# A change to a kernel

A Trainium2 kernel in raw Bass. Each change is traced through the code before it is run; then its result is given, and at the end why.

## The inputs

From the reference program:

~~~python
D_MODEL = 1024
BATCH = 1
SEQ = 1024
DEPTH = 1
DEC_BATCH = 8
DEC_SEQ = 4
PAST_LEN = 256
PAGE_SIZE = 128
HEAD_DIM = 64
W_FOX = D_MODEL // 4
W_NSA = D_MODEL // 4
W_HG = D_MODEL // 2
H_FOX = W_FOX // HEAD_DIM
H_NSA = W_NSA // HEAD_DIM
DK_HG = 128
DV_HG = 128
H_HG = W_HG // DV_HG
N_NSA_BRANCH_KV = 6
P_IN = 3 * W_FOX + H_FOX + W_NSA + N_NSA_BRANCH_KV * HEAD_DIM + 3 * H_NSA + 2 * H_HG * DK_HG + 2 * W_HG
Q_BLOCK = 128
FOX_FGATE_BIAS = 4.0
CMP_LEN = 32
CMP_STRIDE = 16
CMP_HIDDEN = 128
SLC_LEN = 64
SLC_TOPN = 16
N_LOCAL_FORCED = 2
WINDOW = 512
N_BUCKETS = 32
MAX_DIST = 128
HG_CHUNK = 64
N_EXPERTS = 16
N_GROUPS = 4
E_PER_GROUP = N_EXPERTS // N_GROUPS
TOPK = 2
D_EXPERT = 256
ALPHA = (2 * DEPTH) ** 0.25
BETA = (8 * DEPTH) ** -0.25
EPS = 1e-5
NEG = -1e30
BIG = 1e30
TINY = 1e-30
F32 = jnp.float32
kernel_name = 'hybrid_fox_nsa_hgrn2_grouped_moe_step'
~~~

The reference program's inputs, by name, type and shape:

~~~text
x_prompt: float32 [1, 1024, 1024]
x_sample: float32 [8, 4, 1024]
cache_fox_kv: float32 [1, 20, 128, 2, 4, 64]
cache_fox_logf: float32 [1, 20, 128, 4]
cache_nsa_kv: float32 [1, 20, 128, 4, 64]
state_nsa_win: float32 [1, 8, 256, 2, 64]
state_hgrn: float32 [1, 8, 4, 128, 128]
page_table: int32 [8, 2]
ln_in_g: float32 [1024]
ln_in_b: float32 [1024]
w_in: float32 [1, 1024, 3472]
b_in: float32 [1, 3472]
hg_lb_logits: float32 [1, 512]
hg_norm_g: float32 [1, 128]
nsa_cmp_w1: float32 [1, 2, 32, 64, 128]
nsa_cmp_w2: float32 [1, 2, 128, 64]
nsa_cmp_pe: float32 [1, 2, 32, 64]
rel_bias_table: float32 [32, 4]
w_out: float32 [1, 1024, 1024]
ln1_g: float32 [1, 1024]
ln1_b: float32 [1, 1024]
router_w: float32 [1024, 16]
router_bias: float32 [16]
exp_w1: float32 [1, 16, 1024, 256]
exp_w3: float32 [1, 16, 1024, 256]
exp_w2: float32 [1, 16, 256, 1024]
ln2_g: float32 [1, 1024]
ln2_b: float32 [1, 1024]
~~~

## The kernel

This version passes the check below. Parts that the changes do not touch are left out, as marked.

~~~python
import math
from contextlib import ExitStack
import numpy as np
import concourse.bass as bass
from concourse import mybir
F32 = mybir.dt.float32
I32 = mybir.dt.int32
ALU = mybir.AluOpType
ACT = mybir.ActivationFunctionType
AXX = mybir.AxisListType.X
P = 128
D = 1024
NC = D // P
SEQ = 1024
DB, DS = 8, 4
NS = DB * DS
NTOK = SEQ + NS
NT = 9
PAST, PAGE = 256, 128
NP = PAST // PAGE
H, HD = 4, 64
WIN, NCMP, NCMPS = 512, 63, 15
NE, FE = 16, 256
TILES = NE + (2 * NTOK - NE) // P
SLOTS = TILES * P
ALPHA = 2 ** 0.25
EPS = 1e-5
MASKED = -1e30
FLOOR = -1e29
TINY = 1e-30
LEVELS = (64, 32, 16, 8, 4, 2, 1)
CHUNKS = ((0, 512), (512, 512), (1024, 32))
FQ, FK, FV, FF, NQ, NKV, NG, HQ, HF, HI, HG = 0, 256, 512, 768, 772, 1028, 1412, 1424, 1936, 2448, 2960
P_IN = 3472
SLCW, WINW = 1151, 767
STRIPW = SLCW + WINW
SK = PAST + NS
SKC = SK + NCMPS
def rows(t):
    return P if t < 8 else NS
def bucket(n):
    return n if n < 16 else min(31, 16 + int(np.float32(math.log(n / 16)) / math.log(8) * 16 + 1e-6))
CONST = {}
def shape_constants():
    parts, at = [], 0
    def put(name, a):
        nonlocal at
        full = np.zeros((P, a.shape[1]), np.float32)
        full[:a.shape[0]] = a
        CONST[name] = (at, a.shape[1])
        parts.append(full)
        at += a.shape[1]
# ... lines 53 to 82 left out
    put("steps", np.tile(np.arange(NT) * float(P), (P, 1)))
    put("tiles", np.tile(np.arange(TILES) * 1.0, (P, 1)))
    put("token", (np.arange(NT)[None, :] * P + i[:, None] < NTOK))
    put("iota16", np.tile(np.arange(16) - 99.0, (P, 1)))
# ... lines 87 to 101 left out
CW = sum(w for _, w in CONST.values())
class Events:
    def __init__(self, nc, ctx, known):
        self.nc, self.ctx, self.known = nc, ctx, known
        self.sems, self.count, self.at = {}, {}, {}
    def sem(self, name):
        if name not in self.sems:
            self.sems[name] = self.ctx.enter_context(self.nc.semaphore(name))
            self.count[name] = 0
        return self.sems[name]
    def add(self, key, n, events):
        s = self.sem(key)
        self.count[key] += n
        for x in events:
            self.at[x] = (key, self.count[key])
        return s, n
class Engine:
    def __init__(self, ev, e, name):
        self.ev, self.e, self.name, self.jobs = ev, e, name, {}
    def stage(self, name):
        self.key = f"{name}_by_{self.name}"
    def at(self, event):
        key, n = self.ev.known[event] if self.ev.known else ("counting", 1)
        return self.ev.sem(key), n
    def own(self):
        return self.ev.sem(self.last), self.ev.count[self.last]
    def done(self, *events):
        self.last = self.key
        return self.ev.add(self.key, 1, events)
    def moved(self, key, event=None):
        return self.ev.add(key, 16, [event or key])
    def free(self, ring):
        n = self.jobs.get(ring, -1) + 1
        return self.at(("drained", ring, n - 4) if n >= 4 else "consts_in")
    def bank(self, ring):
        n = self.jobs[ring] = self.jobs.get(ring, -1) + 1
        return self.banks[ring][n % 4]
    def filled(self, ring, *events):
        return self.done(("filled", ring, self.jobs[ring]), *events)
    def full(self, ring):
        return self.at(("filled", ring, self.jobs.get(ring, -1) + 1))
    def job(self, ring):
        return self.bank(ring)
    def drained(self, ring, *events):
        return self.done(("drained", ring, self.jobs[ring]), *events)
def build(nc, t_in, t_out, known):
    ctx = ExitStack()
    with ctx:
        return program(nc, ctx, t_in, t_out, known)
def program(nc, ctx, I, O_, known):
    ev = Events(nc, ctx, known)
    arena = ctx.enter_context(nc.sbuf_tensor("arena", [P, 53200], F32))
    banks = {r: [ctx.enter_context(nc.psum_tensor(f"{r}{n}", [P, 512], F32))[:, :] for n in range(4)] for r in ("vec", "act")}
    x_spill = nc.dram_tensor("x_spill", (P, NT * D), F32, kind="Internal").ap()
    strip_rows = nc.dram_tensor("strip_rows", (H, P, STRIPW), F32, kind="Internal").ap()
    class Zone:
        def __init__(self, at):
            self.at = at
        def take(self, n, *shape, dt=F32):
            a = arena[:, self.at:self.at + n]
            self.at += n
            assert self.at <= 53200, self.at
            if dt is not F32:
                a = a.bitcast(dt)
            if len(shape) == 1:
                a = a.rearrange("p (a b) -> p a b", a=shape[0])
            if len(shape) == 2:
                a = a.rearrange("p (a b c) -> p a b c", a=shape[0], b=shape[1])
            return a
    def skew(base, offset, *dims):
        return bass.AP(base.tensor, base.offset + offset, [list(base.ap[0])] + [list(d) for d in dims])
    z = Zone(0)
    consts = z.take(CW)
    C = {n: consts[:, a:a + w] for n, (a, w) in CONST.items()}
    ident, ones = C["ident"], C["ones"]
# ... lines 177 to 182 left out
    oTh = z.take(4 * NTOK, 4)
    body = z.at
    top = 53200 - (8 * 512 + 32 * P + 2 * P + P + 2 + 240 + 240 + 64 + 64 + 2 * P)
    z = Zone(top)
    OT = z.take(8 * 512, 8)
    w1c, w2 = z.take(32 * P, 32), z.take(2 * P, 2)
    pe_sb, pc = z.take(P), z.take(2)
    gx, gu, KC, VC = z.take(240), z.take(240), z.take(64), z.take(64)
    w2d = z.take(2 * P)
    X1 = Zone(body).take(NT * D, NT)
    tail = 53200 - 2 * 4096 - NC * NTOK
    z = Zone(tail)
    xT = z.take(NC * NTOK, NC)
    W = [z.take(4096, NC) for _ in range(2)]
    z = Zone(body)
    V, b_v, lvmask, reset, bcol = z.take(NT * 512, NT), z.take(512), z.take(1024, 8, dt=I32), z.take(NTOK), z.take(20)
    hz, hk, hb, hq, hy, hs, qe, ke = (z.take(NTOK) for _ in range(8))
    lev = [z.take(NTOK) for _ in range(2)]
    AT, ATs, Sall, KeT = z.take(SEQ, 8), z.take(NS), z.take(9 * P, 9), z.take(9 * P, 9)
    S0, VM, ebl = z.take(DB * P, DB), z.take(DB * P, DB), z.take(16)
    oraw = hz
    assert z.at <= tail, (z.at, tail)
    z = Zone(body)
    QT = z.take(H * SEQ, H)
    fkv, nkvg = z.take(8 * 512, 8), z.take(8 * 400, 8)
# ... lines 208 to 210 left out
    small = z.take(4 * 16, 4)
    KT, kcvc = z.take(4 * SEQ, 4), z.take(NTOK)
    strip_s, strip_w, negc, foxdiag = z.take(1024), z.take(640), z.take(1024), z.take(SEQ, 8)
    zs = Zone(z.at)
    S = [z.take(1024) for _ in range(4)]
    PT = [z.take(1024, 8) for _ in range(2)]
    assert z.at <= top, (z.at, top)
    onehot, strip_tmp = zs.take(STRIPW), zs.take(STRIPW)
    z = Zone(body)
    oTa = z.take(4 * NTOK, 4)
    Fc, Nc, Wc = z.take(DB * NP * 512, DB, NP), z.take(DB * NP * 256, DB, NP), z.take(DB * NP * P, DB, NP)
    LFc, LFr, LFn = z.take(DB * NP * H, DB, NP), z.take(NP * P, NP), z.take(P)
    FKT, KVT, T1 = z.take(2 * DB * PAST, 2, DB), z.take(DB * PAST, DB), z.take(DB * PAST, DB)
    KTn = z.take(4 * NS, 4)
    QS, QSall, QN, QNall = z.take(2 * DB * P, 2, DB), z.take(2 * P, 2), z.take(DB * P, DB), z.take(P)
    tabX, TX, s_bias, f_bias = z.take(H), z.take(P), z.take(SKC), z.take(SK)
    zl = Zone(CW)
    Ss = [zl.take(SK) for _ in range(4)]
    PTs = [z.take(3 * P, 3) for _ in range(4)]
    KCs, VCs = z.take(120), z.take(DB * 64, DB)
    sg, sm, ss, gsel = z.take(12), z.take(8), z.take(8), z.take(4)
    pt_sb = z.take(16, dt=I32)
    assert z.at <= top, (z.at, top)
    z = Zone(body + 4 * NTOK)
    X, x1T = z.take(NT * D, NT), z.take(NC * NTOK, NC)
    Wo = Zone(z.at).take(NC * D, NC)
    Wgu, Wd = z.take(2 * NC * 512, 2 * NC), z.take(2 * 2 * D, 4)
    gathered = Zone(z.at - 12288).take(8 * D, 8)
    zr = Zone(z.at)
    rs, rb, rm, r1, r2, slot = (zr.take(NT * NE, NT) for _ in range(6))
    rbias, rg, rgm, rt1, rt2, rw = zr.take(NE), zr.take(NT * 4, NT), zr.take(NT * 4, NT), zr.take(NT), zr.take(NT), zr.take(NC * NE, NC)
    csum, cnt, ntl, cum, rcmp = zr.take(10 * NE, 10), zr.take(NE), zr.take(NE), zr.take(NE), zr.take(TILES * NE, TILES)
    ek, change, flip, par = zr.take(TILES), zr.take(TILES), zr.take(TILES), zr.take(TILES)
    c12, s12 = zr.take(2 * NT, 2), zr.take(2 * NT, 2)
    s_int, ek_int, change_int, par_int = zr.take(2 * NT, 2, dt=I32), zr.take(TILES, dt=I32), zr.take(TILES, dt=I32), zr.take(TILES, dt=I32)
    zx = Zone(zr.at)
    hid, hT = [zx.take(FE) for _ in range(2)], [zx.take(2 * P, 2) for _ in range(2)]
    eb = [zx.take(FE) for _ in range(2)]
    xg = [zx.take(D, NC) for _ in range(2)]
    zy = Zone(body + 4 * NTOK + NT * D)
    xgT = [zy.take(D, NC) for _ in range(2)]
    ysb = [zy.take(D, 2) for _ in range(2)]
    w_blocks = [[(0, HI, 512)]]
    for h in range(H):
        w_blocks.append([(0, HQ + h * P, P), (P, HF + h * P, P), (2 * P, HG + h * P, P)])
    w_blocks.append([x for h in range(H) for x in ((h * P, FQ + h * HD, HD), (h * P + HD, NQ + h * HD, HD))])
    w_blocks.append([(0, FK, 512)])
    w_blocks.append([(0, NKV, 396), (396, FF, 4)])
    w_view = I["w_in"][0].rearrange("(c p) n -> p c n", p=P)
    UNITS = [(h, kind, i) for h in range(H) for i in range(8) for kind in ("fox", "slc", "win", "cmp")]
    def unit_keys(kind, i):
        if kind == "cmp":
            return 0, min(8 * i + 7, NCMP), 1
        first = max(0, i - 4) if kind == "win" else 0
        return first * P, (i + 1 - first) * P, i + 1 - first
    def transpose_rings(u, nb):
        return [("act", "vec")[(u + j) % 2] for j in range((nb + 3) // 4)]
    xt_bank, ht_bank = (banks["act"][0], banks["vec"][0]), banks["act"][1]
    gu_bank, dn_bank = (banks["vec"][1], banks["vec"][2]), (banks["act"][2], banks["vec"][3])
    msem = {n: ctx.enter_context(nc.semaphore(f"moe_{n}")) for n in
            ("x0_loaded", "x1_loaded", "w0_loaded", "w1_loaded", "xt_filled", "xt_by_act", "xt_by_vec", "gu_filled", "exp_done",
             "silu_steps", "hidden_done", "ht_filled", "ht_done", "dn_filled", "y_by_act", "y_by_vec", "y0_stored", "y1_stored")}
    x_rows = nc.dram_tensor("x_rows", (SLOTS, D), F32, kind="Internal").ap()
    y_rows = nc.dram_tensor("y_rows", (SLOTS, D), F32, kind="Internal").ap()
    block = ctx.enter_context(nc.Block())
    def bcast(src, n):
        return bass.AP(src.tensor, src.offset, [[0, P], [1, n]])
    def after(k, n):
        return not isinstance(k, int) or k >= n
    def load_tile(e, k, b):
        at = bass.ds(k, 1)
        e.dma_start(xg[b], x_rows[bass.ds(k * P, P)].rearrange("p (c n) -> p c n", c=NC)).then_inc(msem[f"x{b}_loaded"], 16)
        expert = e.value_load(ek_int[0:1, at], min_val=0, max_val=NE - 1)
        half = e.value_load(par_int[0:1, at], min_val=0, max_val=1)
        fresh = e.value_load(change_int[0:1, at], min_val=0, max_val=1)
        return expert, half, fresh
    def load_expert(e, b, expert, half, fresh):
        one = bass.ds(expert, 1)
        for dst, src in ((Wgu[:, bass.ds(half * NC, NC), 0:FE], I["exp_w1"]), (Wgu[:, bass.ds(half * NC, NC), FE:], I["exp_w3"]),
                         (Wd[:, bass.ds(half * 2, 2), :], I["exp_w2"])):
            e.dma_start(dst, src[0, one].rearrange("e (c p) f -> p (e c) f", p=P), cond=fresh).then_inc(msem[f"w{b}_loaded"], 16)
    @block.sync
    def _(e):
        E = Engine(ev, e, "sync")
        xp, xs = I["x_prompt"][0], I["x_sample"].rearrange("b t d -> (b t) d")
        for t in range(NT):
            e.dma_start(X1[:rows(t), t, :], xp[t * P:(t + 1) * P] if t < 8 else xs).then_inc(*E.moved(f"x{t}_in"))
        e.dma_start(ln_g, bcast(I["ln_in_g"], D)).then_inc(*E.moved("ln_in"))
        e.dma_start(ln_b, bcast(I["ln_in_b"], D)).then_inc(*E.moved("ln_in"))
        e.dma_start(consts, I["consts"]).then_inc(*E.moved("consts_in"))
        def load_w(k):
            if k >= 2:
                e.wait_ge(*E.at(("w_in used", k - 2)))
            for a, c, n in w_blocks[k]:
                e.dma_start(W[k % 2][:, :, a:a + n], w_view[:, :, c:c + n]).then_inc(*E.moved(f"w{k % 2}_in", ("w_in", k)))
        load_w(0)
        load_w(1)
        e.wait_ge(*E.at("x transposed pe"))
# ... lines 309 to 340 left out
        for h in range(H):
            if h:
                e.wait_ge(*E.at(("strips used", h - 1)))
            at = strip_rows.offset + h * P * STRIPW
            e.dma_start(strip_s, bass.AP(strip_rows.tensor, at + 127, [[STRIPW - 1, P], [1, 1024]])).then_inc(*E.moved("strip_in", ("strips", h)))
            e.dma_start(strip_w, bass.AP(strip_rows.tensor, at + SLCW + 127, [[STRIPW - 1, P], [1, 640]])).then_inc(*E.moved("strip_in", ("strips", h)))
        e.wait_ge(*E.at("prompt attention done"))
        e.wait_ge(*E.at("kv_out"))
# ... lines 349 to 352 left out
        kvp = I["cache_fox_kv"][0].rearrange("n p k h d -> n p (k h d)")
        nkp = I["cache_nsa_kv"][0].rearrange("n p k d -> n p (k d)")
        lfp = I["cache_fox_logf"][0]
        for n in range(DB * NP):
            page = e.value_load(pt_sb[0:1, n:n + 1], min_val=0, max_val=kvp.shape[0] - 1)
            bb, jj = n // NP, n % NP
            e.dma_start(Fc[:, bb, jj, :], kvp[bass.ds(page, 1)].rearrange("a p x -> p (a x)")).then_inc(*E.moved("cache_in"))
            e.dma_start(Nc[:, bb, jj, :], nkp[bass.ds(page, 1)].rearrange("a p x -> p (a x)")).then_inc(*E.moved("cache_in"))
            e.dma_start(LFc[:, bb, jj, :], lfp[bass.ds(page, 1)].rearrange("a p x -> p (a x)")).then_inc(*E.moved("cache_in"))
        for bb in range(DB):
            e.dma_start(Wc[:, bb], I["state_nsa_win"][0, bb].rearrange("(j p) k d -> p j (k d)", p=P)).then_inc(*E.moved("cache_in"))
        e.wait_ge(*E.at("sample attention done"))
        for t in range(NT):
            e.dma_start(X[:rows(t), t, :], x_spill[:rows(t), t * D:(t + 1) * D]).then_inc(*E.moved("xres_in"))
        e.dma_start(Wo, I["w_out"][0].rearrange("(c p) n -> p c n", p=P)).then_inc(*E.moved("wo_in"))
        e.dma_start(ln_g, bcast(I["ln1_g"][0], D)).then_inc(*E.moved("ln1_in"))
        e.dma_start(ln_b, bcast(I["ln1_b"][0], D)).then_inc(*E.moved("ln1_in"))
        e.wait_ge(*E.at("projected out"))
        e.dma_start(rw, I["router_w"].rearrange("(c p) n -> p c n", p=P)).then_inc(*E.moved("router_in"))
        e.dma_start(rbias, bcast(I["router_bias"], NE)).then_inc(*E.moved("router_in"))
        e.wait_ge(*E.at("x1 normalised"))
        e.dma_start(ln_g, bcast(I["ln2_g"][0], D)).then_inc(*E.moved("ln2_in"))
        e.dma_start(ln_b, bcast(I["ln2_b"][0], D)).then_inc(*E.moved("ln2_in"))
        e.wait_ge(*E.at("router done"))
        e.wait_ge(*E.at("rows scattered"))
        for k in range(2):
            load_expert(e, k, *load_tile(e, k, k))
        with e.Fori(1, TILES // 2) as i:
            for b in range(2):
                e.wait_ge(msem["xt_filled"], 4 * i + 2 * b - 2)
                regs = load_tile(e, 2 * i + b, b)
                e.wait_ge(msem["dn_filled"], 4 * i + 2 * b - 2)
                load_expert(e, b, *regs)
        yp, ys = O_["y_prompt"][0], O_["y_sample"].rearrange("b t d -> (b t) d")
        for t in range(NT):
            e.wait_ge(*E.at(("y normalised", t)))
            e.dma_start(yp[t * P:(t + 1) * P] if t < 8 else ys, X[:rows(t), t, :]).then_inc(*E.moved("y_out"))
        e.wait_ge(*E.at("y_out"))
    @block.tensor
    def _(e):
        E = Engine(ev, e, "tensor")
        E.banks = banks
        mm = e.matmul
        E.stage("p1")
        e.wait_ge(*E.at("consts_in"))
        for t in range(NT):
            e.wait_ge(*E.at(("x normal", t)))
            r = rows(t)
            for half in range(2):
                ring = "act" if half else "vec"
                e.wait_ge(*E.free(ring))
                bk = E.bank(ring)
                for c in range(4):
                    last = e.transpose(bk[:, c * P:c * P + r], X1[:r, t, (4 * half + c) * P:(4 * half + c + 1) * P], ident[:r, :r])
                last.then_inc(*E.filled(ring, "x transposed pe"))
        def channel_major(k, m, col, ring):
            for a, n in CHUNKS:
                e.wait_ge(*E.free(ring))
                bk = E.bank(ring)
                for c in range(NC):
                    last = mm(bk[:, 0:n], W[k % 2][:, c, col:col + P], xT[:, c, a:a + n], start=c == 0, stop=c == NC - 1)
                last.then_inc(*E.filled(ring, ("w_in used", k)))
        def token_major(k, width, ring):
            for t in range(NT):
                r = rows(t)
                e.wait_ge(*E.free(ring))
                bk = E.bank(ring)
                for c in range(NC):
                    last = mm(bk[:r, 0:width], xT[:, c, t * P:t * P + r], W[k % 2][:, c, 0:width], start=c == 0, stop=c == NC - 1)
                last.then_inc(*E.filled(ring, ("w_in used", k)))
        e.wait_ge(*E.at("xT by vec"))
# ... lines 424 to 426 left out
        def hgrn_project(h):
            e.wait_ge(*E.at(("w_in", 1 + h)))
            for m in range(3):
                channel_major(1 + h, m, m * P, "act")
        hgrn_project(0)
        for h in range(H):
# ... lines 433 to 491 left out
            for a, n in CHUNKS:
                e.wait_ge(*E.free("act"))
                bk = E.bank("act")
                mm(bk[:, 0:n], ones, lev[0][:, a:a + n], start=True, stop=True).then_inc(*E.filled("act", ("sums", h)))
            if h < H - 1:
                hgrn_project(h + 1)
# ... lines 498 to 547 left out
        def decay_rows(h):
            for g in range(2):
                e.wait_ge(*E.free("vec"))
                bk = E.bank("vec")
                for c in range(4):
                    lf = LF[:, 4 * g + c, h:h + 1].to_broadcast([P, P])
                    last = mm(bk[:, c * P:(c + 1) * P], lf, C["negtri"], start=True, stop=True)
                last.then_inc(*E.filled("vec"))
        def scores(u):
            h, kind, i = UNITS[u]
            first, L, nb = unit_keys(kind, i)
            s = slice(0, 64) if kind == "fox" else slice(64, 128)
            q = QT[s, h, i * P:(i + 1) * P]
            for a in range(0, L, 512):
                n = min(512, L - a)
                k = {"fox": KT[0:64, h], "slc": KT[64:128, 0], "win": KT[64:128, 1], "cmp": KC[64:128]}[kind]
                e.wait_ge(*E.free("vec"))
                bk = E.bank("vec")
                mm(bk[:, 0:n], q, k[:, first + a:first + a + n], start=True, stop=True).then_inc(*E.filled("vec"))
        def transposes(u):
            h, kind, i = UNITS[u]
            _, L, nb = unit_keys(kind, i)
            e.wait_ge(*E.at(("probs", u)))
            for j, ring in enumerate(transpose_rings(u, nb)):
                e.wait_ge(*E.free(ring))
                bk = E.bank(ring)
                for c in range(min(4, nb - 4 * j)):
                    n = min(P, L)
                    last = e.transpose(bk[:n, c * P:(c + 1) * P], S[u % 4][:, (4 * j + c) * P:(4 * j + c) * P + n], ident)
                last.then_inc(*E.filled(ring))
# ... lines 578 to 730 left out
        for t in range(NT):
            r = rows(t)
            for half in range(2):
                e.wait_ge(*E.free("vec"))
                bk = E.bank("vec")
                for c in range(NC):
                    src = oTa[:, c, :] if c < 4 else oTh[:, c - 4, :]
                    last = mm(bk[:r], src[:, t * P:t * P + r], Wo[:, c, half * 512:(half + 1) * 512], start=c == 0, stop=c == NC - 1)
                last.then_inc(*E.filled("vec", "projected out"))
        for t in range(NT):
            e.wait_ge(*E.at(("x1", t)))
            r = rows(t)
            for half in range(2):
                ring = "act" if half else "vec"
                e.wait_ge(*E.free(ring))
                bk = E.bank(ring)
                for c in range(4):
                    last = e.transpose(bk[:, c * P:c * P + r], X[:r, t, (4 * half + c) * P:(4 * half + c + 1) * P], ident[:r, :r])
                last.then_inc(*E.filled(ring, ("x1 read", t)))
        e.wait_ge(*E.at("x1T by act"))
# ... lines 751 to 754 left out
        for t in range(NT):
            r = rows(t)
            for c in range(NC):
                last = mm(bk[:r, t * NE:(t + 1) * NE], x1T[:, c, t * P:t * P + r], rw[:, c, :], start=c == 0, stop=c == NC - 1)
        last.then_inc(*E.filled("vec"))
        e.wait_ge(*E.at("choices"))
        e.wait_ge(*E.free("vec"))
        bk = E.bank("vec")
        for t in range(NT):
            o = slice(t * NE, (t + 1) * NE)
            mm(bk[:, o], C["before"], rm[:, t, :], start=True, stop=False)
            mm(bk[:, o], ones, csum[:, t, :], start=False, stop=True)
        mm(bk[:, NT * NE:(NT + 1) * NE], ones, csum[:, NT, :], start=True, stop=True).then_inc(*E.filled("vec"))
        e.wait_ge(*E.at("router done"))
        def turn_rows(k, b):
            e.wait_ge(msem[f"x{b}_loaded"], 8 * k - 8 * b + 16)
            if after(k, 1):
                e.wait_ge(msem["xt_by_act"], k)
                e.wait_ge(msem["xt_by_vec"], k)
            for half in range(2):
                for c in range(4):
                    last = e.transpose(xt_bank[half][:, c * P:(c + 1) * P], xg[b][:, 4 * half + c, :], ident)
                last.then_inc(msem["xt_filled"], 1)
        def turn_hidden(k, b):
            e.wait_ge(msem["hidden_done"], k + 2)
            e.wait_ge(msem["ht_done"], k + 1)
            e.transpose(ht_bank[:, 0:P], hid[b][:, 0:P], ident)
            e.transpose(ht_bank[:, P:2 * P], hid[b][:, P:2 * P], ident).then_inc(msem["ht_filled"], 1)
        def gate_up(k, b):
            half = e.value_load(par_int[0:1, bass.ds(k, 1)], min_val=0, max_val=1)
            e.wait_ge(msem["xt_by_act"], k + 1)
            e.wait_ge(msem["xt_by_vec"], k + 1)
            e.wait_ge(msem[f"w{b}_loaded"], 24 * k - 24 * b + 48)
            if after(k, 1):
                e.wait_ge(msem["hidden_done"], k)
            for c in range(NC):
                w = Wgu[:, bass.ds(half * NC + c, 1), :].rearrange("p a n -> p (a n)")
                last = mm(gu_bank[b], xgT[b][:, c, :], w, start=c == 0, stop=c == NC - 1)
            last.then_inc(msem["gu_filled"], 1)
        def down(k, b):
            half = e.value_load(par_int[0:1, bass.ds(k, 1)], min_val=0, max_val=1)
            e.wait_ge(msem["ht_done"], k + 2)
            for o, done in enumerate(("y_by_act", "y_by_vec")):
                e.wait_ge(msem[done], k + 1)
                for f in range(2):
                    w = Wd[:, bass.ds(half * 2 + f, 1), o * 512:(o + 1) * 512].rearrange("p a n -> p (a n)")
                    last = mm(dn_bank[o], hT[b][:, f, :], w, start=f == 0, stop=f == 1)
                last.then_inc(msem["dn_filled"], 1)
        turn_rows(0, 0)
        turn_rows(1, 1)
        gate_up(0, 0)
        def two_tiles(i):
            for b in range(2):
                k = 2 * i + 1 + b
                turn_rows(k + 1, b)
                turn_hidden(k - 1, b)
                gate_up(k, 1 - b)
                down(k - 1, b)
        two_tiles(0)
        with e.Fori(1, TILES // 2 - 1) as i:
            two_tiles(i)
        turn_hidden(TILES - 2, 0)
        gate_up(TILES - 1, 1)
        down(TILES - 2, 0)
        turn_hidden(TILES - 1, 1)
        down(TILES - 1, 1)
    @block.scalar
    def _(e):
        E = Engine(ev, e, "scalar")
        E.banks = banks
        act = e.activation
        def rsqrt_of_variance(tag):
            E.stage(tag)
            e.wait_ge(*E.at(("variances", tag)))
            act(rstd, rstd, ACT.Ln).then_inc(*E.done())
            e.wait_ge(*E.own())
            act(rstd, rstd, ACT.Exp, scale=-0.5).then_inc(*E.done(("rstd", tag)))
        def transposed(dst, tag):
            for t in range(NT):
                r = rows(t)
                e.wait_ge(*E.full("act"))
                bk = E.job("act")
                e.copy(dst[:, 4:8, t * P:t * P + r], bk.rearrange("p (c n) -> p c n", c=4)[:, :, 0:r]).then_inc(*E.drained("act", tag))
        rsqrt_of_variance("ln0")
        transposed(xT, "xT by act")
        e.wait_ge(*E.at("hgrn_in"))
        for h in range(H):
# ... lines 842 to 862 left out
            for l in range(7):
                n = NTOK if l >= 5 else SEQ
                e.wait_ge(*E.at(("diff", h, l)))
                act(lev[l % 2][:, 0:n], lev[l % 2][:, 0:n], ACT.Exp).then_inc(*E.done(("decay", h, l)))
# ... lines 867 to 914 left out
        def gelu_exp(n, tag):
            e.wait_ge(*E.at((tag, "inner")))
            act(gu[:, 0:n], gu[:, 0:n], ACT.Exp, scale=-1.5957691216057308).then_inc(*E.done((tag, "exp")))
# ... lines 918 to 920 left out
        for it in range(n + 3):
# ... lines 922 to 934 left out
            if u < n:
                h, kind, i = UNITS[u]
                _, L, _ = unit_keys(kind, i)
# ... lines 938 to 958 left out
        def rows_turned(k, b):
            e.wait_ge(msem["xt_filled"], 2 * k + 1)
            if after(k, 2):
                e.wait_ge(msem["gu_filled"], k - 1)
            e.copy(xgT[b][:, 0:4, :], xt_bank[0].rearrange("p (c n) -> p c n", c=4)).then_inc(msem["xt_by_act"], 1)
        def gate_exp(k, b):
            e.wait_ge(msem["gu_filled"], k + 1)
            if after(k, 1):
                e.wait_ge(msem["hidden_done"], k)
            act(eb[b], gu_bank[b][:, 0:FE], ACT.Exp, scale=-1.0).then_inc(msem["exp_done"], 1)
        def hidden_turned(k, b):
            e.wait_ge(msem["ht_filled"], k + 1)
            e.copy(hT[b], ht_bank[:, 0:2 * P].rearrange("p (c n) -> p c n", c=2)).then_inc(msem["ht_done"], 1)
        def output(k, b):
            e.wait_ge(msem["dn_filled"], 2 * k + 1)
            if after(k, 2):
                e.wait_ge(msem[f"y{b}_stored"], 8 * k - 8 * b)
            e.copy(ysb[b][:, 0, :], dn_bank[0]).then_inc(msem["y_by_act"], 1)
# ... lines 977 to 979 left out
        gate_exp(0, 0)
        def two_tiles(i):
            for b in range(2):
                k = 2 * i + 1 + b
                rows_turned(k + 1, b)
                hidden_turned(k - 1, b)
                gate_exp(k, 1 - b)
                output(k - 1, b)
# ... lines 988 to 997 left out
    def _(e):
        E = Engine(ev, e, "vector")
        E.banks = banks
        tt, ts, stt, cp = e.tensor_tensor, e.tensor_scalar, e.scalar_tensor_tensor, e.tensor_copy
        def layer_norm(Xt, tag, loaded, name):
            e.memset(mv, 1.0).then_inc(*E.done())
            for t in range(NT):
                r = rows(t)
                loaded(t)
                for half in range(2):
                    e.bn_stats(stats[:r, t, 6 * half:6 * half + 6], Xt[:r, t, 512 * half:512 * half + 512]).then_inc(*E.done())
            e.wait_ge(*E.own())
            for t in range(NT):
                r = rows(t)
                e.bn_aggr(mv[:r, t, :], stats[:r, t, :]).then_inc(*E.done())
            e.wait_ge(*E.own())
            ts(rstd, mv[:, :, 1], EPS, None, ALU.add).then_inc(*E.done(("variances", tag)))
            e.wait_ge(*E.at(f"{tag}_in" if tag != "ln0" else "ln_in"))
            for t in range(NT):
                r = rows(t)
                stt(Xt[:r, t, :], Xt[:r, t, :], mv[:r, t, 0:1], ln_g[:r], ALU.subtract, ALU.mult).then_inc(*E.done())
            e.wait_ge(*E.own())
            e.wait_ge(*E.at(("rstd", tag)))
            for t in range(NT):
                r = rows(t)
                stt(Xt[:r, t, :], Xt[:r, t, :], rstd[:r, t:t + 1], ln_b[:r], ALU.mult, ALU.add).then_inc(*E.done((name, t)))
        def transposed(dst, tag):
            for t in range(NT):
                r = rows(t)
                e.wait_ge(*E.full("vec"))
                bk = E.job("vec")
                cp(dst[:, 0:4, t * P:t * P + r], bk.rearrange("p (c n) -> p c n", c=4)[:, :, 0:r]).then_inc(*E.drained("vec", tag))
# ... lines 1030 to 1048 left out
        for h in range(H):
            e.wait_ge(*E.own())
            e.wait_ge(*E.at(("softplus", h)))
            e.wait_ge(*E.at(("projected", h, 1)))
            stt(lev[0], hz, 0.0, ke, ALU.min, ALU.subtract).then_inc(*E.done())
            e.wait_ge(*E.own())
            tt(hk, lev[0], hz, ALU.subtract).then_inc(*E.done(("g-z", h)))
# ... lines 1056 to 1068 left out
            def views(x, l):
                n = NTOK if l >= 5 else SEQ
                return x[:, 0:n].rearrange("p (n two m) -> p n two m", two=2, m=LEVELS[l])
            def refs(l):
                m, n = LEVELS[l], (NTOK if l >= 5 else SEQ)
                return skew(hb, m - 1, [2 * m, n // (2 * m)], [0, m])
# ... lines 1075 to 1099 left out
            vb = V[:NS, 8, h * P:(h + 1) * P].unsqueeze(1).to_broadcast([NS, DB, P])
            tt(VM[:NS], vb, C["s_batch"][:NS].unsqueeze(2).to_broadcast([NS, DB, P]), ALU.mult).then_inc(*E.done(("VM", h)))
            for g in range(2):
                e.wait_ge(*E.full("vec"))
# ... lines 1104 to 1119 left out
            e.wait_ge(*E.at(("gate exp", h)))
            ts(hs, hs, 1.0, None, ALU.add).then_inc(*E.done())
            e.wait_ge(*E.own())
            e.reciprocal(hs, hs).then_inc(*E.done())
# ... lines 1124 to 1126 left out
            e.wait_ge(*E.at(("hgrn outputs", h)))
            stt(oraw, oraw, bcol[:, 12:13], lev[1], ALU.mult, ALU.mult).then_inc(*E.done())
            e.wait_ge(*E.own())
            tt(oTh[:, h, :], oraw, hy, ALU.mult).then_inc(*E.done(("hgrn done", h)))
# ... lines 1131 to 1133 left out
        e.wait_ge(*E.at(("hgrn done", H - 1)))
        ts(bcolq, bcolq, HD ** -0.5, None, ALU.mult).then_inc(*E.done("bcolq ready"))
        for t in range(NT):
            r = rows(t)
# ... lines 1138 to 1154 left out
        e.wait_ge(*E.at("gate exps"))
        stt(LF, tmp9[:, :, 0:4], 0.0, LF, ALU.min, ALU.subtract).then_inc(*E.done("LF ready"))
        ts(GT, GT, 1.0, None, ALU.add).then_inc(*E.done())
        e.wait_ge(*E.own())
        e.reciprocal(GT, GT).then_inc(*E.done())
        E.stage("p3")
        e.wait_ge(*E.at("tab_in"))
        cp(tabB[:33], tab33[:33].unsqueeze(2).to_broadcast([33, H, P])).then_inc(*E.done("tabB"))
        for t in range(8):
            e.wait_ge(*E.full("vec"))
# ... lines 1165 to 1170 left out
        def gelu(n, tag):
# ... lines 1172 to 1174 left out
            e.wait_ge(*E.own())
            ts(u, u, 0.044715, 1.0, ALU.mult, ALU.add).then_inc(*E.done())
            e.wait_ge(*E.own())
            tt(u, u, x, ALU.mult).then_inc(*E.done((tag, "inner")))
            e.wait_ge(*E.at((tag, "exp")))
            ts(u, u, 1.0, None, ALU.add).then_inc(*E.done())
            e.wait_ge(*E.own())
            e.reciprocal(u, u).then_inc(*E.done())
            e.wait_ge(*E.own())
            tt(x, x, u, ALU.mult).then_inc(*E.done(tag))
        for kv in range(2):
# ... lines 1186 to 1188 left out
            e.wait_ge(*E.own())
            ts(gx[:, NCMP * kv:NCMP * (kv + 1)], bk[:, 0:NCMP], pc[:, kv:kv + 1], None, ALU.add).then_inc(*E.drained("vec"))
        for k in range(2):
            cp(w2d[:, 64 * k:64 * k + 64], w2[:, 0, 0:64]).then_inc(*E.done())
# ... lines 1193 to 1200 left out
        def decay_rows(h):
            e.wait_ge(*E.own())
            for g in range(2):
                e.wait_ge(*E.full("vec"))
                bk = E.job("vec")
                for c in range(4):
                    n = 4 * g + c
                    e.wait_ge(*E.own())
                    carry = negc[:, n * P - 1:n * P] if n else 0.0
                    i = ts(negc[:, n * P:(n + 1) * P], bk[:, c * P:(c + 1) * P], carry, None, ALU.add)
                    i.then_inc(*(E.done() if c < 3 else E.drained("vec", ("negc", h))))
        def scores(u):
# ... lines 1213 to 1242 left out
            used = [("strips used", h)] if u % 32 == 31 else []
            ts(sm_[:, 0:1], sm_[:, 4 + m:5 + m], -1.0, None, ALU.mult).then_inc(*E.done(("scores", u), *used))
        def finish(u):
            h, kind, i = UNITS[u]
            sm_ = small[:, u % 4]
            e.wait_ge(*E.full("vec"))
            bk = E.job("vec")
            ts(sm_[:, 2:3], sm_[:, 1:2], TINY, None, ALU.max).then_inc(*E.done())
            e.wait_ge(*E.own())
            e.reciprocal(sm_[:, 2:3], sm_[:, 2:3]).then_inc(*E.done())
# ... lines 1253 to 1314 left out
        tt(TX.rearrange(bhq, b=DB, h=H), skew(tabX, 0, [0, DB], [1, H], [0, DS]),
                C["s_expand"].rearrange(bhq, b=DB, h=H), ALU.mult).then_inc(*E.done("sample operands"))
# ... lines 1317 to 1324 left out
        tt(sg.rearrange("p (g h) -> p g h", g=3), bk[:, 0:12].rearrange("p (h g) -> p g h", g=3),
                            C["s_head"].unsqueeze(1).to_broadcast([P, 3, H]), ALU.mult).then_inc(*E.drained("vec"))
        e.wait_ge(*E.own())
        e.tensor_reduce(gsel[:, 0:3], sg.rearrange("p (g h) -> p g h", g=3), AXX, ALU.add).then_inc(*E.done())
        for kv in range(2):
            e.wait_ge(*E.full("vec"))
            bk = E.job("vec")
            ts(gx[:, 120 * kv:120 * (kv + 1)], bk[:, 0:120], pc[:, kv:kv + 1], None, ALU.add).then_inc(*E.drained("vec"))
        gelu(240, "sample cmp hidden")
        e.wait_ge(*E.full("vec"))
# ... lines 1335 to 1339 left out
        for k in range(4):
# ... lines 1341 to 1346 left out
            e.wait_ge(*E.own())
            ts(sm[:, k:k + 1], sm[:, 4 + k:5 + k], -1.0, None, ALU.mult).then_inc(*E.done(("sample scores", k)))
        for k in range(4):
            w = SK if k < 3 else NCMPS
            e.wait_ge(*E.at(("sample exp", k)))
            ts(ss[:, 4 + k:5 + k], ss[:, k:k + 1], TINY, None, ALU.max).then_inc(*E.done())
            e.wait_ge(*E.own())
            e.reciprocal(ss[:, 4 + k:5 + k], ss[:, 4 + k:5 + k]).then_inc(*E.done())
# ... lines 1355 to 1380 left out
        for t in range(NT):
            r = rows(t)
            for half in range(2):
                x = X[:r, t, half * 512:(half + 1) * 512]
                e.wait_ge(*E.full("vec"))
                bk = E.job("vec")
                stt(x, x, ALPHA, bk[:r], ALU.mult, ALU.add).then_inc(*E.drained("vec"))
        e.wait_ge(*E.own())
        layer_norm(X, "ln1", lambda t: None, "x1")
# ... lines 1390 to 1395 left out
        e.wait_ge(*E.own())
        cp(rs[:, 0:8, :], bk[:, 0:8 * NE].rearrange("p (t n) -> p t n", n=NE)).then_inc(*E.done())
        cp(rs[:NS, 8, :], bk[:NS, 8 * NE:9 * NE]).then_inc(*E.drained("vec", "router logits"))
        e.wait_ge(*E.at("router exp"))
        b3 = [P, NT, NE]
        def step(ins, *ev_):
            ins.then_inc(*E.done(*ev_))
            e.wait_ge(*E.own())
# ... lines 1404 to 1408 left out
        for a in range(4):
            for b in range(a + 1, 4):
                dst = rg if first else rgm
                step(tt(dst, g4[:, :, :, a], g4[:, :, :, b], ALU.add))
                if not first:
                    step(tt(rg, rg, rgm, ALU.max))
                first = False
        def first_best(scores_, n, best, out):
            step(e.tensor_reduce(best, scores_, AXX, ALU.max))
            step(tt(out, scores_, best.unsqueeze(2).to_broadcast([P, NT, n]), ALU.is_equal))
            step(tt(out, out, C["iota16"][:, 0:n].unsqueeze(1).to_broadcast([P, NT, n]), ALU.mult))
            step(e.tensor_reduce(best, out, AXX, ALU.min))
            step(tt(out, out, best.unsqueeze(2).to_broadcast([P, NT, n]), ALU.is_equal))
        first_best(rg, 4, rt1, rgm)
        step(cp(rm.rearrange("p t (g j) -> p (t g) j", g=4), rgm.rearrange("p t g -> p (t g)").unsqueeze(2).to_broadcast([P, NT * 4, 4])))
        step(tt(rb, rb, rm, ALU.mult))
        step(ts(rm, rm, -1.0, -MASKED, ALU.add, ALU.mult))
        step(tt(rb, rb, rm, ALU.add))
        first_best(rb, NE, rt1, r1)
        step(stt(rb, r1, 2 * MASKED, rb, ALU.mult, ALU.add))
        first_best(rb, NE, rt1, r2)
        valid = C["token"].unsqueeze(2).to_broadcast(b3)
        for r in (r1, r2):
            step(tt(r, r, valid, ALU.mult))
# ... lines 1433 to 1436 left out
        for n, r in enumerate((r1, r2)):
            step(tt(rb, r, rs, ALU.mult))
            step(e.tensor_reduce(c12[:, n, :], rb, AXX, ALU.add))
        step(tt(rt1, c12[:, 0, :], c12[:, 1, :], ALU.add))
        step(ts(rt1, rt1, TINY, None, ALU.max))
        step(e.reciprocal(rt1, rt1))
        step(tt(c12, c12, rt1.unsqueeze(1).to_broadcast([P, 2, NT]), ALU.mult))
        e.wait_ge(*E.full("vec"))
        bk = E.job("vec")
        step(cp(cnt, bk[:, NT * NE:(NT + 1) * NE]))
        big = [P, NE, NT]
        cmp9 = rb.rearrange("p t n -> p (t n)").rearrange("p (n t) -> p n t", n=NE)
        step(tt(cmp9, cnt.unsqueeze(2).to_broadcast(big), C["steps"].unsqueeze(1).to_broadcast(big), ALU.is_gt))
        step(e.tensor_reduce(ntl, cmp9, AXX, ALU.add))
        step(e.tensor_tensor_scan(cum, ones[:, 0:NE], ntl, 0.0, ALU.mult, ALU.add))
        step(tt(cnt, cum, ntl, ALU.subtract))
        step(ts(cnt, cnt, float(P), None, ALU.mult))
        tt(slot, bk[:, 0:NT * NE].rearrange("p (t n) -> p t n", n=NE), cnt.unsqueeze(1).to_broadcast(b3), ALU.add).then_inc(*E.drained("vec"))
        e.wait_ge(*E.own())
        for n, r in enumerate((r1, r2)):
            step(tt(rb, r, slot, ALU.mult))
            step(e.tensor_reduce(s12[:, n, :], rb, AXX, ALU.add))
        step(cp(s_int, s12), "row numbers")
        tn = [P, TILES, NE]
        step(tt(rcmp, cum.unsqueeze(1).to_broadcast(tn), C["tiles"].unsqueeze(2).to_broadcast(tn), ALU.is_le))
        step(e.tensor_reduce(ek, rcmp, AXX, ALU.add))
        step(ts(ek, ek, NE - 1.0, None, ALU.min))
        step(e.memset(change, 1.0))
        step(tt(change[:, 1:], ek[:, 1:], ek[:, 0:TILES - 1], ALU.not_equal))
        step(ts(flip, change, -2.0, 1.0, ALU.mult, ALU.add))
        step(e.tensor_tensor_scan(par, flip, change, 1.0, ALU.mult, ALU.add))
        step(cp(ek_int, ek))
        step(cp(change_int, change))
        for n in ("hidden_done", "ht_done", "y_by_act", "y_by_vec"):
            e.sem_inc(msem[n], 1)
        step(cp(par_int, par), "router done")
        def rows_turned(k, b):
            e.wait_ge(msem["xt_filled"], 2 * k + 2)
            if after(k, 2):
                e.wait_ge(msem["gu_filled"], k - 1)
            cp(xgT[b][:, 4:8, :], xt_bank[1].rearrange("p (c n) -> p c n", c=4)).then_inc(msem["xt_by_vec"], 1)
        def silu(k, b):
            g, u = gu_bank[b][:, 0:FE], gu_bank[b][:, FE:]
            e.wait_ge(msem["exp_done"], k + 1)
            ts(eb[b], eb[b], 1.0, None, ALU.add).then_inc(msem["silu_steps"], 1)
            e.wait_ge(msem["silu_steps"], 3 * k + 1)
            e.reciprocal(eb[b], eb[b]).then_inc(msem["silu_steps"], 1)
            e.wait_ge(msem["silu_steps"], 3 * k + 2)
            tt(eb[b], eb[b], g, ALU.mult).then_inc(msem["silu_steps"], 1)
            e.wait_ge(msem["silu_steps"], 3 * k + 3)
            tt(hid[b], eb[b], u, ALU.mult).then_inc(msem["hidden_done"], 1)
        def output(k, b):
            e.wait_ge(msem["dn_filled"], 2 * k + 2)
            if after(k, 2):
                e.wait_ge(msem[f"y{b}_stored"], 8 * k - 8 * b)
            cp(ysb[b][:, 1, :], dn_bank[1]).then_inc(msem["y_by_vec"], 1)
        rows_turned(0, 0)
        rows_turned(1, 1)
        silu(0, 0)
        def two_tiles(i):
            for b in range(2):
                k = 2 * i + 1 + b
                rows_turned(k + 1, b)
                silu(k, 1 - b)
                output(k - 1, b)
        two_tiles(0)
        with e.Fori(1, TILES // 2 - 1) as i:
            two_tiles(i)
        silu(TILES - 1, 1)
        output(TILES - 2, 0)
        output(TILES - 1, 1)
        E.stage("combine")
        e.wait_ge(*E.at("residual scaled"))
        for t in range(NT):
            r = rows(t)
            e.wait_ge(*E.at(("gathered", t)))
            for n in range(2):
                stt(X[:r, t, :], gathered[:r, 2 * (t % 4) + n, :], c12[:r, n, t:t + 1], X[:r, t, :], ALU.mult, ALU.add).then_inc(*E.done(("combined", t)))
                e.wait_ge(*E.own())
        E.stage("p7")
        layer_norm(X, "ln2", lambda t: None, "y normalised")
    @block.gpsimd
    def _(e):
        E = Engine(ev, e, "gpsimd")
        tt = e.tensor_tensor
# ... lines 1522 to 1558 left out
        e.wait_ge(*E.own())
        e.dma_start(x_rows.rearrange("(k p) n -> p k n", p=P), ln_g.unsqueeze(1).to_broadcast([P, TILES, D])).then_inc(*E.moved("zeros stored"))
        for h in range(H):
            e.wait_ge(*E.at(("negc", h)))
            tt(foxdiag, negc.rearrange("p (t k) -> p t k", t=8), C["diagmask"].unsqueeze(1).to_broadcast([P, 8, P]), ALU.add).then_inc(*E.done(("foxdiag", h)))
        E.stage("p4")
        e.wait_ge(*E.at("prompt attention done"))
# ... lines 1566 to 1581 left out
        def store(k, b):
            e.wait_ge(msem["y_by_act"], k + 2)
            e.wait_ge(msem["y_by_vec"], k + 2)
            e.dma_start(y_rows[bass.ds(k * P, P)].rearrange("p (c n) -> p c n", c=2), ysb[b]).then_inc(msem[f"y{b}_stored"], 16)
        with e.Fori(0, TILES // 2) as i:
            for b in range(2):
                store(2 * i + b, b)
        for b in range(2):
            e.wait_ge(msem[f"y{b}_stored"], 16 * (TILES // 2))
        for t in range(NT):
            if t >= 4:
                e.wait_ge(*E.at(("combined", t - 4)))
            for n in range(2):
                e.indirect_dma_start(gathered[:rows(t), 2 * (t % 4) + n, :], None, y_rows,
                                     bass.IndirectOffsetOnAxis(ap=s_int[:rows(t), n, t:t + 1], axis=0)).then_inc(*E.moved(f"gather{t % 4}", ("gathered", t)))
    return dict(ev.at)
OUTPUTS = [("y_prompt", (1, SEQ, D)), ("y_sample", (DB, DS, D)), ("new_fox_kv_p", (1, 1, SEQ, 2, H, HD)),
# ... lines 1599 to 1601 left out
def kernel(**inputs):
# ... lines 1603 to 1608 left out
    for _ in range(2):
        nc = bacc.Bacc("TRN2", target_bir_lowering=False, num_devices=1)
        t_in = {n: nc.dram_tensor(f"in_{n}", a.shape, mybir.dt.from_np(a.dtype), kind="ExternalInput").ap() for n, a in arrays.items()}
        t_out = {n: nc.dram_tensor(f"out_{n}", s, F32, kind="ExternalOutput").ap() for n, s in OUTPUTS}
# ... lines 1613 to 1616 left out
~~~

## The check

Each version is built for the chip and then run in the instruction-level simulator with its race detector on. The run must end, and the outputs must be finite and agree with the reference within bounds. A version can fail by a data race, a semaphore race, a deadlock, NaN or inf, wrong values, a read of memory that it has not written, or a refusal by the build. The simulator fills memory that was never written with NaN and refuses most reads of bytes that still belong to an earlier tile.

## Change 1, to the kernel above

~~~diff
--- before.py
+++ after.py
@@ -234,7 +234,8 @@
     z = Zone(body + 4 * NTOK)
     X, x1T = z.take(NT * D, NT), z.take(NC * NTOK, NC)
     Wo = Zone(z.at).take(NC * D, NC)
-    Wgu, Wd = z.take(2 * NC * 512, 2 * NC), z.take(2 * 2 * D, 4)
+    Wgu = z.take(3 * NC * 512, 3 * NC)
+    Wd = Zone(body - 4 * NTOK).take(3 * 2 * D, 6)
     gathered = Zone(z.at - 12288).take(8 * D, 8)
     zr = Zone(z.at)
     rs, rb, rm, r1, r2, slot = (zr.take(NT * NE, NT) for _ in range(6))
@@ -268,7 +269,7 @@
     xt_bank, ht_bank = (banks["act"][0], banks["vec"][0]), banks["act"][1]
     gu_bank, dn_bank = (banks["vec"][1], banks["vec"][2]), (banks["act"][2], banks["vec"][3])
     msem = {n: ctx.enter_context(nc.semaphore(f"moe_{n}")) for n in
-            ("x0_loaded", "x1_loaded", "w0_loaded", "w1_loaded", "xt_filled", "xt_by_act", "xt_by_vec", "gu_filled", "exp_done",
+            ("x0_loaded", "x1_loaded", "w0_loaded", "w1_loaded", "w2_loaded", "w3_loaded", "xt_filled", "xt_by_act", "xt_by_vec", "gu_filled", "exp_done",
              "silu_steps", "hidden_done", "ht_filled", "ht_done", "dn_filled", "y_by_act", "y_by_vec", "y0_stored", "y1_stored")}
     x_rows = nc.dram_tensor("x_rows", (SLOTS, D), F32, kind="Internal").ap()
     y_rows = nc.dram_tensor("y_rows", (SLOTS, D), F32, kind="Internal").ap()
@@ -277,11 +278,12 @@
         return bass.AP(src.tensor, src.offset, [[0, P], [1, n]])
     def after(k, n):
         return not isinstance(k, int) or k >= n
-    def load_tile(e, k, b):
+    def load_rows(e, k, b):
+        e.dma_start(xg[b], x_rows[bass.ds(k * P, P)].rearrange("p (c n) -> p c n", c=NC)).then_inc(msem[f"x{b}_loaded"], 16)
+    def expert_of(e, k):
         at = bass.ds(k, 1)
-        e.dma_start(xg[b], x_rows[bass.ds(k * P, P)].rearrange("p (c n) -> p c n", c=NC)).then_inc(msem[f"x{b}_loaded"], 16)
         expert = e.value_load(ek_int[0:1, at], min_val=0, max_val=NE - 1)
-        half = e.value_load(par_int[0:1, at], min_val=0, max_val=1)
+        half = e.value_load(par_int[0:1, at], min_val=0, max_val=2)
         fresh = e.value_load(change_int[0:1, at], min_val=0, max_val=1)
         return expert, half, fresh
     def load_expert(e, b, expert, half, fresh):
@@ -374,15 +376,27 @@
         e.dma_start(ln_g, bcast(I["ln2_g"][0], D)).then_inc(*E.moved("ln2_in"))
         e.dma_start(ln_b, bcast(I["ln2_b"][0], D)).then_inc(*E.moved("ln2_in"))
         e.wait_ge(*E.at("router done"))
+        for k in range(3):
+            load_expert(e, k, *expert_of(e, k))
         e.wait_ge(*E.at("rows scattered"))
         for k in range(2):
-            load_expert(e, k, *load_tile(e, k, k))
-        with e.Fori(1, TILES // 2) as i:
-            for b in range(2):
-                e.wait_ge(msem["xt_filled"], 4 * i + 2 * b - 2)
-                regs = load_tile(e, 2 * i + b, b)
-                e.wait_ge(msem["dn_filled"], 4 * i + 2 * b - 2)
-                load_expert(e, b, *regs)
+            load_rows(e, k, k)
+        def load_ahead(k, b):
+            if not isinstance(k, int) or k < TILES - 1:
+                e.wait_ge(msem["xt_filled"], 2 * k)
+                load_rows(e, k + 1, 1 - b % 2)
+            regs = expert_of(e, k)
+            e.wait_ge(msem["dn_filled"], 2 * k - 4)
+            load_expert(e, b, *regs)
+        for k in range(2, 4):
+            e.wait_ge(msem["xt_filled"], 2 * k - 2)
+            load_rows(e, k, k % 2)
+        load_ahead(3, 3)
+        with e.Fori(1, TILES // 4 - 1) as i:
+            for b in range(4):
+                load_ahead(4 * i + b, b)
+        for b in range(4):
+            load_ahead(TILES - 4 + b, b)
         yp, ys = O_["y_prompt"][0], O_["y_sample"].rearrange("b t d -> (b t) d")
         for t in range(NT):
             e.wait_ge(*E.at(("y normalised", t)))
@@ -780,11 +794,11 @@
             e.wait_ge(msem["ht_done"], k + 1)
             e.transpose(ht_bank[:, 0:P], hid[b][:, 0:P], ident)
             e.transpose(ht_bank[:, P:2 * P], hid[b][:, P:2 * P], ident).then_inc(msem["ht_filled"], 1)
-        def gate_up(k, b):
-            half = e.value_load(par_int[0:1, bass.ds(k, 1)], min_val=0, max_val=1)
+        def gate_up(k, b, w4):
+            half = e.value_load(par_int[0:1, bass.ds(k, 1)], min_val=0, max_val=2)
             e.wait_ge(msem["xt_by_act"], k + 1)
             e.wait_ge(msem["xt_by_vec"], k + 1)
-            e.wait_ge(msem[f"w{b}_loaded"], 24 * k - 24 * b + 48)
+            e.wait_ge(msem[f"w{w4}_loaded"], 12 * k - 12 * w4 + 48)
             if after(k, 1):
                 e.wait_ge(msem["hidden_done"], k)
             for c in range(NC):
@@ -792,7 +806,7 @@
                 last = mm(gu_bank[b], xgT[b][:, c, :], w, start=c == 0, stop=c == NC - 1)
             last.then_inc(msem["gu_filled"], 1)
         def down(k, b):
-            half = e.value_load(par_int[0:1, bass.ds(k, 1)], min_val=0, max_val=1)
+            half = e.value_load(par_int[0:1, bass.ds(k, 1)], min_val=0, max_val=2)
             e.wait_ge(msem["ht_done"], k + 2)
             for o, done in enumerate(("y_by_act", "y_by_vec")):
                 e.wait_ge(msem[done], k + 1)
@@ -802,19 +816,20 @@
                 last.then_inc(msem["dn_filled"], 1)
         turn_rows(0, 0)
         turn_rows(1, 1)
-        gate_up(0, 0)
-        def two_tiles(i):
-            for b in range(2):
-                k = 2 * i + 1 + b
-                turn_rows(k + 1, b)
-                turn_hidden(k - 1, b)
-                gate_up(k, 1 - b)
-                down(k - 1, b)
-        two_tiles(0)
-        with e.Fori(1, TILES // 2 - 1) as i:
-            two_tiles(i)
+        gate_up(0, 0, 0)
+        def four_tiles(i, n):
+            for b in range(n):
+                k = 4 * i + 1 + b
+                turn_rows(k + 1, b % 2)
+                turn_hidden(k - 1, b % 2)
+                gate_up(k, 1 - b % 2, (1 + b) % 4)
+                down(k - 1, b % 2)
+        four_tiles(0, 4)
+        with e.Fori(1, TILES // 4 - 1) as i:
+            four_tiles(i, 4)
+        four_tiles(TILES // 4 - 1, 2)
         turn_hidden(TILES - 2, 0)
-        gate_up(TILES - 1, 1)
+        gate_up(TILES - 1, 1, 3)
         down(TILES - 2, 0)
         turn_hidden(TILES - 1, 1)
         down(TILES - 1, 1)
@@ -1463,8 +1478,11 @@
         step(ts(ek, ek, NE - 1.0, None, ALU.min))
         step(e.memset(change, 1.0))
         step(tt(change[:, 1:], ek[:, 1:], ek[:, 0:TILES - 1], ALU.not_equal))
-        step(ts(flip, change, -2.0, 1.0, ALU.mult, ALU.add))
-        step(e.tensor_tensor_scan(par, flip, change, 1.0, ALU.mult, ALU.add))
+        step(e.tensor_tensor_scan(flip, ones[:, 0:TILES], change, -1.0, ALU.mult, ALU.add))
+        step(ts(par[:, 0:NE], C["tiles"][:, 0:NE], 3.0, 3.0, ALU.mult, ALU.add))
+        step(tt(rcmp, par[:, 0:NE].unsqueeze(1).to_broadcast(tn), flip.unsqueeze(2).to_broadcast(tn), ALU.is_le))
+        step(e.tensor_reduce(par, rcmp, AXX, ALU.add))
+        step(stt(par, par, -3.0, flip, ALU.mult, ALU.add))
         step(cp(ek_int, ek))
         step(cp(change_int, change))
         for n in ("hidden_done", "ht_done", "y_by_act", "y_by_vec"):
~~~

### Trace

1. Hunks in order.
   - Zones: `Wgu` becomes 3 halves (24 rows of 512). `Wd` leaves that zone for `Zone(body - 4 * NTOK)`, 6 rows of 1024.
   - `msem`: adds `w2_loaded` and `w3_loaded`.
   - Helpers: `load_tile` splits into `load_rows` and `expert_of`; `half` ranges over 0..2.
   - Sync: experts 0..2 load before "rows scattered"; rows and experts then run through `load_ahead`, unrolled by 4.
   - Tensor: `gate_up` takes `w4`; the loop is unrolled by 4 with a two-tile tail.
   - Vector: `par` becomes a running count modulo 3, using `flip`, `rcmp` and `C["tiles"]`.

2. Space. Before, `Wgu` and `Wd` took 8192 + 4096 = 12288 floats. Now `Wgu` alone takes 3·8·512 = 12288. So `z.at` is unchanged, and `gathered`, `zr`, `zx` and `xg` keep their addresses. `gathered` covers the first 8192 floats of `Wgu`, as it did before; slot 2 lies outside it.

3. What lies under the new `Wd`? `oTh = z.take(4 * NTOK, 4)` is directly followed by `body = z.at`, so `Wd` starts at the start of `oTh`. Its 6144 floats cover all 4224 of `oTh` and the first 1920 of `oTa`. `X` starts at `body + 4 * NTOK`, 2304 floats past the end of `Wd`. The printed readers of `oTh` and `oTa` in this phase are the output-projection matmuls, whose last increment carries "projected out". Sync executes `e.wait_ge(*E.at("projected out"))` before it loads `rw`, so every later sync DMA follows those reads. The attention writes precede those reads. `xgT` and `ysb` start at `body + 4 * NTOK + NT * D`, clear of `Wd`.

4. What lies under `Wgu` when loads start before "rows scattered"? `Wo` occupies its first 8192 floats and is read only by the same projection matmuls; "projected out" closes that. The last 4096 floats were `Wd`'s. Does the scatter read any of this? Lines 1566 to 1581 are left out; the printed layout gives `X` as the x1 store, and nothing printed puts scatter data in `Wgu` or `oTh`. The row loads themselves remain after `e.wait_ge(*E.at("rows scattered"))`, so `x_rows` is complete before it is read. `ek_int`, `change_int` and `par_int` are covered by "router done".

5. The slot number. `change[0]` is 1, and the scan is state = 1·state + change from -1, so `flip` is 0 at tile 0 and rises by 1 at each new expert, to at most 15. `par[:, 0:NE]` becomes 3, 6, ..., 48. `rcmp[t, n]` is 1 where 3(n+1) ≤ flip[t]; the sum over n is floor(flip/3), so `par` ends as flip − 3·floor(flip/3). For flip 0, 1, 2, 3, 15 this gives 0, 1, 2, 0, 0. The reduce overwrites `par` only after `rcmp` has been made, because `step` waits after each instruction. `tn` is defined above, `rcmp` is no longer needed for `ek`, and `ones` is wide enough (it is a 128-column stationary operand elsewhere). All operands are SBUF fp32 starting at partition 0. The values 0..2 convert exactly to int32. The largest indices are 2·8 + 8 = 24 of 24 rows and 2·2 + 2 = 4 + 2 = 6 of 6 rows.

6. TILES = 16 + 2096 // 128 = 32. Tiles covered by sync for experts: 0, 1, 2, then 3, then the loop i = 1..6 gives 4..27, then 28..31. Rows: 0, 1, 2, 3; `load_ahead(3)` gives 4; the loop gives 5..28; the tail k = 28, 29, 30 gives 29, 30, 31, and k = 31 skips. Row buffers: k = 3 uses 1 − 1 = 0 for tile 4; k = 4 uses 1 for tile 5; k = 30, b = 2 uses 1 for tile 31. All match parity.
   Tensor: `four_tiles(0, 4)` takes k = 1..4, the loop k = 5..28, `four_tiles(7, 2)` k = 29, 30, then 31 explicitly. `turn_rows` reaches tile 31 at k = 30. With k = 4i + 1 + b, the parity arguments are b % 2 for tiles k + 1 and k − 1, and 1 − b % 2 for k. The unchanged Scalar and Vector loops cover the same tiles in the same order.

7. Semaphore thresholds for weights. Each tile adds 3·16 = 48 to `w{k % 4}_loaded`. The wait is 12k − 12·w4 + 48: k = 0 gives 48, k = 4 (w4 = 0) gives 96, k = 28 gives 384, k = 31 (w4 = 3) gives 384. Could the load of tile k + 4 raise the semaphore before the wait for tile k? That load waits for `dn_filled` ≥ 2(k+4) − 4 = 2k + 4, which means `down(k + 1)` finished, after `gate_up(k)` on the tensor queue. So no partial counts mix. Skipped conditional DMAs must still increment, which the existing `cond=fresh` loads already require. The Trainium skill's DMA page warns against sharing one semaphore between DMAs in flight with intermediate waits; here the only wait is for all three, the full 48.

8. Can a fresh load overwrite weights still in use? A fresh tile k with count f reuses the slot of count f − 3. Tile k − 1 has f − 1 and tile k − 2 at least f − 2, so the old expert's last tile is at most k − 3. The wait `e.wait_ge(msem["dn_filled"], 2 * k - 4)` is 2(k − 2), reached when `down(k − 3)` completes; k = 3 waits for 2, k = 31 for 58. `dn_filled` is attached to matmuls, and the Trainium skill's TensorE page says matmuls start and finish in program order, so `gate_up(k − 3)` is finished as well. For tiles 0..2, distinct fresh experts have distinct slots, so no wait is needed. For a stale tile the load is skipped, and its weights were already waited for by an earlier `gate_up`.

9. Row buffers: `load_rows(k + 1)` reuses the buffer of tile k − 1 and waits for `xt_filled` ≥ 2k, two increments per tile, so both halves of tile k − 1 are transposed. For k = 2 and 3 the early loop waits 2 and 4. The waits 8k − 8b + 16 still match 16 per use, with one load of a buffer in flight.

10. Deadlock? `turn_rows(k + 1)` needs sync past `load_expert(k − 1)`, which needs `dn_filled` ≥ 2k − 6; at that point tensor has issued `down(k − 2)`, giving 2k − 2. It also needs `xt_filled` ≥ 2k, given by `turn_rows(k − 1)`. `gate_up(k)` needs `dn_filled` 2k − 4, already behind. First trips: rows 2 come after tile 0 turned; rows 4 after tile 2 turned; expert 3 after `down(0)`, all earlier on the tensor queue than their users. In the tail, `gate_up(31)` needs 58 while `down(29)` has already given 60.

11. End of phase: `gathered` writes follow all y stores, hence all `down`, hence all `gate_up` and their weight waits. Extra `value_load`s raise register use on sync and tensor; no printed line shows a limit being hit, and the values of one call are short-lived. Two more semaphores against the 256 on the core, of which some are reserved, is small, though the total is not printed.

12. Weighing: no fault appears in counts, slots or order. The riskiest new access is `Wd` over `oTh` and `oTa`, closed by the "projected out" wait on sync; next is three-slot reuse, closed by `2 * k - 4`. Remaining doubt lies with the unseen scatter lines and register allocation. The forecast is a pass.

Verdict before the run: it passes the check (chance of passing: 87 in 100).

### Result

The version passed the check.

## Why change 1 passed

A near version deadlocked:

~~~text
DeadlockException: Deadlock detected!
simulate(): machine quiescent with 5 timeline(s) still parked — deadlock:
  Core 0: PE waits for SP, SP waits for PE.
  The program has branches, so an instruction said to be still to come may never run.
  Core 0: PE is stuck at I-6114 (EventSemaphore, just before kernel.py:789): moe_x1_loaded (Sem101) is 16 and must be >= 32. SP I-855 (DMACopy, kernel.py:282) would add 16, but comes 1 instruction after I-12998, where SP is stuck; 3 more instructions would add to it.
[cut]
~~~

From that version to this one:

~~~diff
--- before.py
+++ after.py
@@ -389,6 +389,7 @@
             e.wait_ge(msem["dn_filled"], 2 * k - 4)
             load_expert(e, b, *regs)
-        e.wait_ge(msem["xt_filled"], 2)
-        load_rows(e, 2, 0)
+        for k in range(2, 4):
+            e.wait_ge(msem["xt_filled"], 2 * k - 2)
+            load_rows(e, k, k % 2)
         load_ahead(3, 3)
         with e.Fori(1, TILES // 4 - 1) as i:
~~~

The easiest place to break is the order of the row loads, since `load_ahead(k, b)` loads rows for `k + 1` but weights for `k`. Rows for tiles 0 and 1 come from the first loop and `load_ahead(3, 3)` brings tile 4, so tile 2 must be loaded before it, and tile 3 before the wait for `xt_filled` 8 in `load_ahead(4, 0)`; the code loads both before it. The line that keeps this right is `for k in range(2, 4):` with `load_rows(e, k, k % 2)`: tile 2 into `xg[0]` after `xt_filled` 2, tile 3 into `xg[1]` after `xt_filled` 4.

The near version loaded only tile 2 there. Tile 3's rows were missing, so `turn_rows(3, 1)` waits for `x1_loaded` ≥ 8·3 − 8 + 16 = 32 while only tile 1's load has counted 16. These are the 16 and 32 of the message. The tensor engine has turned tiles 0 to 2, so `xt_filled` is 6. The sync engine then waits for 8 in `load_ahead(4, 0)`, one instruction before the load that would add 16. That I-12998 is this wait is likely; the message does not print its semaphore. Four printed loads of `xg[1]` follow (two in the loop body, two in the tail), matching I-855 and "3 more instructions". The rule comes from the code and the message: a queue cannot pass a wait whose increment lies behind its own later load.

The trace in hindsight. The forecast was right. Step 6, listing rows "0, 1, 2, 3" before tile 4, and step 9, with the early waits 2 and 4, decided the point that the near version broke; step 10 then walked the waits and found each increment ahead of its wait. Step 12 named `Wd` and slot reuse as riskiest, not the row prefetch. Step 4 rested on left-out scatter lines, and step 11 left register use open; the result settles both for the simulator and the build only. A run on a chip is not run.

To carry over. When a prefetch loop is split so that rows run one tile ahead of weights, list which statement loads each of the first tiles, and check that no wait on the loading queue needs a tile which that queue loads only afterwards.
